# Reuse tracking of the value and gate buffers in the differential-attention stage, and the pace at which projection and attention steps are interleaved

A Trainium2 kernel in raw Bass, reviewed for correctness before it was run.

## The reference

~~~python
import math
import jax, jax.numpy as jnp
from jax import lax
import numpy as np
D_MODEL = 1024
BATCH = 1
SEQ = 512
DEPTH = 1
CHUNK = 64
N_ATTN_HEADS = 8
HEAD_DIM = 64
ATTN_WIDTH = N_ATTN_HEADS * HEAD_DIM
CONV_GROUPS = 8
CONV_WIDTH_CH = 512
CONV_K = 3
Q_BLOCK = 128
FFN_HIDDEN = int(math.ceil(8 * D_MODEL / 3 / 256) * 256)
RMS_EPS = 1e-6
_COLS = [ATTN_WIDTH, ATTN_WIDTH, ATTN_WIDTH, N_ATTN_HEADS,
         CONV_WIDTH_CH, CONV_WIDTH_CH, CONV_WIDTH_CH,
         D_MODEL, D_MODEL]
IN_COLS = sum(_COLS)
_SPLITS = list(np.cumsum(_COLS)[:-1])
def rmsnorm(x, g):
    xf = x.astype(jnp.float32)
    y = xf * lax.rsqrt(jnp.mean(xf * xf, axis=-1, keepdims=True) + RMS_EPS)
    return (y * g.astype(jnp.float32)).astype(x.dtype)
def causal_depthwise_conv(z, w):
    c = z.shape[-1]
    return lax.conv_general_dilated(
        z, w[:, None, :].astype(z.dtype), window_strides=(1,),
        padding=[(CONV_K - 1, 0)], dimension_numbers=("NWC", "WIO", "NWC"),
        feature_group_count=c)
def forgetting_attention(q, k, v, logf):
    s_len = q.shape[1]
    scale = 1.0 / math.sqrt(q.shape[-1])
    c = jnp.cumsum(logf, axis=1).transpose(0, 2, 1)
    outs = []
    for s0 in range(0, s_len, Q_BLOCK):
        s1 = s0 + Q_BLOCK
        logits = jnp.einsum("bqhd,bkhd->bhqk", q[:, s0:s1], k[:, :s1],
                            preferred_element_type=jnp.float32) * scale
        logits = logits + c[:, :, s0:s1, None] - c[:, :, None, :s1]
        qpos = jnp.arange(s0, s1)[:, None]
        kpos = jnp.arange(s1)[None, :]
        logits = jnp.where(kpos <= qpos, logits, -jnp.inf)
        p = jax.nn.softmax(logits, axis=-1)
        outs.append(jnp.einsum("bhqk,bkhd->bqhd", p.astype(v.dtype), v[:, :s1]))
    return jnp.concatenate(outs, axis=1)
def mixer(h, w_in, b_f, conv_w, w_branch, w_out):
    bsz, s_len, _ = h.shape
    proj = jnp.einsum("bsd,dn->bsn", h, w_in)
    q, k, v, f_logit, g_b, g_c, hc, gate_conv, gate_attn = jnp.split(proj, _SPLITS, axis=-1)
    ya = g_b * causal_depthwise_conv(g_c * hc, conv_w)
    shp = (bsz, s_len, N_ATTN_HEADS, HEAD_DIM)
    logf = jax.nn.log_sigmoid(f_logit.astype(jnp.float32) + b_f.astype(jnp.float32))
    yb = forgetting_attention(q.reshape(shp), k.reshape(shp), v.reshape(shp), logf)
    yb = yb.reshape(bsz, s_len, ATTN_WIDTH)
    ya_d = jnp.einsum("bsc,cd->bsd", ya, w_branch[0])
    yb_d = jnp.einsum("bsc,cd->bsd", yb, w_branch[1])
    merged = jax.nn.sigmoid(gate_conv) * ya_d + jax.nn.sigmoid(gate_attn) * yb_d
    return jnp.einsum("bsd,de->bse", merged, w_out)
def swiglu(h, w_gate_up, w_down):
    gu = jnp.einsum("bsd,df->bsf", h, w_gate_up)
    g, u = jnp.split(gu, 2, axis=-1)
    return jnp.einsum("bsf,fd->bsd", jax.nn.silu(g) * u, w_down)
def first_inputs(seed: int = 0) -> dict:
    key = jax.random.key(seed)
    ks = jax.random.split(key, 12)
    f32 = jnp.float32
    def nrm(k, shape, fan_in):
        return jax.random.normal(k, shape, f32) * (fan_in ** -0.5)
    def gain(k):
        return 1.0 + 0.05 * jax.random.normal(k, (DEPTH, D_MODEL), f32)
    return {
        "x": jax.random.normal(ks[0], (BATCH, SEQ, D_MODEL), f32),
        "norm_mix_pre": gain(ks[1]),
        "norm_mix_post": gain(ks[2]),
        "w_in": nrm(ks[3], (DEPTH, D_MODEL, IN_COLS), D_MODEL),
        "b_f": 2.0 + 0.5 * jax.random.normal(ks[4], (DEPTH, N_ATTN_HEADS), f32),
        "conv_w": nrm(ks[5], (DEPTH, CONV_K, CONV_WIDTH_CH), CONV_K),
        "w_branch": nrm(ks[6], (DEPTH, 2, ATTN_WIDTH, D_MODEL), ATTN_WIDTH),
        "w_out": nrm(ks[7], (DEPTH, D_MODEL, D_MODEL), D_MODEL),
        "norm_ffn_pre": gain(ks[8]),
        "norm_ffn_post": gain(ks[9]),
        "w_gate_up": nrm(ks[10], (DEPTH, D_MODEL, 2 * FFN_HIDDEN), D_MODEL),
        "w_down": nrm(ks[11], (DEPTH, FFN_HIDDEN, D_MODEL), FFN_HIDDEN),
    }
def first_block(x, norm_mix_pre, norm_mix_post, w_in, b_f, conv_w, w_branch, w_out,
              norm_ffn_pre, norm_ffn_post, w_gate_up, w_down):
    for l in range(DEPTH):
        h = rmsnorm(x, norm_mix_pre[l])
        m = mixer(h, w_in[l], b_f[l], conv_w[l], w_branch[l], w_out[l])
        x = x + rmsnorm(m, norm_mix_post[l])
        h = rmsnorm(x, norm_ffn_pre[l])
        f = swiglu(h, w_gate_up[l], w_down[l])
        x = x + rmsnorm(f, norm_ffn_post[l])
    return x
N_MIXERS = 2
EXPAND = 2
BRANCH = EXPAND * D_MODEL
EPS = 1e-6
DA_HEAD = 64
DA_HEADS = BRANCH // (2 * DA_HEAD)
DA_VDIM = 2 * DA_HEAD
S5_GROUP = 16
S5_GROUPS = BRANCH // S5_GROUP
S5_STATE = 64
S5_CHUNK = 128
DT_MIN = 1e-3
DT_MAX = 1e-1
def rms_norm(x, g):
    xf = x.astype(jnp.float32)
    y = xf * lax.rsqrt(jnp.mean(xf * xf, axis=-1, keepdims=True) + EPS)
    return (y * g.astype(jnp.float32)).astype(x.dtype)
def alibi_slopes(n_heads):
    return jnp.asarray(2.0 ** (-8.0 * np.arange(1, n_heads + 1) / n_heads), dtype=jnp.float32)
def lambda_init(layer_idx):
    return 0.8 - 0.6 * math.exp(-0.3 * layer_idx)
def diff_attention_layer(x, norm_g, w_in, q_norm_g, k_norm_g, lam_q1, lam_k1,
                         lam_q2, lam_k2, head_norm_g, w_out, layer_idx):
    b, s, _ = x.shape
    h = rms_norm(x, norm_g)
    q, k, v, z = jnp.split(h @ w_in, 4, axis=-1)
    q = rms_norm(q.reshape(b, s, DA_HEADS, 2, DA_HEAD), q_norm_g) * (DA_HEAD ** -0.5)
    k = rms_norm(k.reshape(b, s, DA_HEADS, 2, DA_HEAD), k_norm_g)
    v = v.reshape(b, s, DA_HEADS, DA_VDIM)
    f32 = jnp.float32
    lam_0 = lambda_init(layer_idx)
    lam = (jnp.exp(jnp.sum(lam_q1.astype(f32) * lam_k1.astype(f32)))
           - jnp.exp(jnp.sum(lam_q2.astype(f32) * lam_k2.astype(f32))) + lam_0)
    slopes = alibi_slopes(DA_HEADS)
    outs = []
    for blk in range(s // Q_BLOCK):
        q0 = blk * Q_BLOCK
        kv_len = q0 + Q_BLOCK
        qb = q[:, q0:kv_len]
        kb = k[:, :kv_len]
        vb = v[:, :kv_len]
        scores = jnp.einsum('bqhmd,bkhmd->bhmqk', qb, kb,
                            preferred_element_type=f32)
        dist = (jnp.arange(q0, kv_len)[:, None] - jnp.arange(kv_len)[None, :]).astype(f32)
        bias = jnp.where(dist >= 0, -slopes[:, None, None] * dist, -jnp.inf)
        probs = jax.nn.softmax(scores + bias[None, :, None], axis=-1)
        weights = probs[:, :, 0] - lam * probs[:, :, 1]
        outs.append(jnp.einsum('bhqk,bkhe->bqhe', weights.astype(v.dtype), vb))
    o = jnp.concatenate(outs, axis=1)
    o = rms_norm(o, head_norm_g) * (1.0 - lam_0)
    o = o.reshape(b, s, BRANCH) * jax.nn.silu(z)
    return x + o @ w_out
def _ssm_combine(e1, e2):
    a1r, a1i, b1r, b1i = e1
    a2r, a2i, b2r, b2i = e2
    return (a2r * a1r - a2i * a1i,
            a2r * a1i + a2i * a1r,
            a2r * b1r - a2i * b1i + b2r,
            a2r * b1i + a2i * b1r + b2i)
def s5_layer(x, norm_g, w_in, lam_re, lam_im, log_dt, b_re, b_im, c_re, c_im,
             d_skip, w_glu, b_glu, w_out):
    b, s, _ = x.shape
    f32 = jnp.float32
    h = rms_norm(x, norm_g)
    u, z = jnp.split(h @ w_in, 2, axis=-1)
    dt = jnp.exp(log_dt.astype(f32))[:, None]
    lr, li = lam_re.astype(f32), lam_im.astype(f32)
    mag = jnp.exp(lr * dt)
    ab_re, ab_im = mag * jnp.cos(li * dt), mag * jnp.sin(li * dt)
    den = lr * lr + li * li
    nr, ni = ab_re - 1.0, ab_im
    g_re = (nr * lr + ni * li) / den
    g_im = (ni * lr - nr * li) / den
    br, bi = b_re.astype(f32), b_im.astype(f32)
    bb_re = g_re[..., None] * br - g_im[..., None] * bi
    bb_im = g_re[..., None] * bi + g_im[..., None] * br
    cr, ci = c_re.astype(f32), c_im.astype(f32)
    n_chunks = s // S5_CHUNK
    ug = u.astype(f32).reshape(b, n_chunks, S5_CHUNK, S5_GROUPS, S5_GROUP)
    ug = jnp.moveaxis(ug, 1, 0)
    a_shape = (b, S5_CHUNK, S5_GROUPS, S5_STATE)
    a_re = jnp.broadcast_to(ab_re, a_shape)
    a_im = jnp.broadcast_to(ab_im, a_shape)
    def chunk_step(carry, u_c):
        h_re, h_im = carry
        bu_re = jnp.einsum('blgc,gpc->blgp', u_c, bb_re)
        bu_im = jnp.einsum('blgc,gpc->blgp', u_c, bb_im)
        acc_re, acc_im, st_re, st_im = lax.associative_scan(
            _ssm_combine, (a_re, a_im, bu_re, bu_im), axis=1)
        st_re = acc_re * h_re[:, None] - acc_im * h_im[:, None] + st_re
        st_im = acc_re * h_im[:, None] + acc_im * h_re[:, None] + st_im
        y = (jnp.einsum('blgp,gcp->blgc', st_re, cr)
             - jnp.einsum('blgp,gcp->blgc', st_im, ci))
        return (st_re[:, -1], st_im[:, -1]), y
    h0 = jnp.zeros((b, S5_GROUPS, S5_STATE), f32)
    _, ys = lax.scan(chunk_step, (h0, h0), ug)
    y = jnp.moveaxis(ys, 0, 1).reshape(b, s, BRANCH)
    y = y + d_skip.astype(f32) * u.astype(f32)
    y = jax.nn.gelu(y)
    y = y * jax.nn.sigmoid(y @ w_glu.astype(f32) + b_glu.astype(f32))
    y = y.astype(x.dtype) * jax.nn.silu(z)
    return x + y @ w_out
def second_inputs(seed: int = 0) -> dict:
    key = jax.random.key(seed)
    ks = jax.random.split(key, 32)
    nrm = jax.random.normal
    f32 = jnp.float32
    D, E, G, P, C = D_MODEL, BRANCH, S5_GROUPS, S5_STATE, S5_GROUP
    inp = {}
    inp['x'] = nrm(ks[0], (BATCH, SEQ, D), f32)
    inp['l0_norm_g'] = 1.0 + 0.02 * nrm(ks[1], (D,), f32)
    inp['l0_w_in'] = nrm(ks[2], (D, 4 * E), f32) * D ** -0.5
    inp['l0_q_norm_g'] = 1.0 + 0.02 * nrm(ks[3], (DA_HEAD,), f32)
    inp['l0_k_norm_g'] = 1.0 + 0.02 * nrm(ks[4], (DA_HEAD,), f32)
    inp['l0_lam_q1'] = 0.1 * nrm(ks[5], (DA_HEAD,), f32)
    inp['l0_lam_k1'] = 0.1 * nrm(ks[6], (DA_HEAD,), f32)
    inp['l0_lam_q2'] = 0.1 * nrm(ks[7], (DA_HEAD,), f32)
    inp['l0_lam_k2'] = 0.1 * nrm(ks[8], (DA_HEAD,), f32)
    inp['l0_head_norm_g'] = 1.0 + 0.02 * nrm(ks[9], (DA_VDIM,), f32)
    inp['l0_w_out'] = nrm(ks[10], (E, D), f32) * E ** -0.5
    inp['l1_norm_g'] = 1.0 + 0.02 * nrm(ks[11], (D,), f32)
    inp['l1_w_in'] = nrm(ks[12], (D, 2 * E), f32) * D ** -0.5
    n = jnp.arange(P, dtype=f32)
    inp['l1_lam_re'] = -0.5 + 0.01 * nrm(ks[13], (G, P), f32)
    inp['l1_lam_im'] = jnp.pi * n[None, :] + 0.01 * nrm(ks[14], (G, P), f32)
    inp['l1_log_dt'] = jax.random.uniform(ks[15], (G,), f32, math.log(DT_MIN), math.log(DT_MAX))
    inp['l1_b_re'] = nrm(ks[16], (G, P, C), f32) * (2.0 * C) ** -0.5
    inp['l1_b_im'] = nrm(ks[17], (G, P, C), f32) * (2.0 * C) ** -0.5
    inp['l1_c_re'] = nrm(ks[18], (G, C, P), f32) * (2.0 * P) ** -0.5
    inp['l1_c_im'] = nrm(ks[19], (G, C, P), f32) * (2.0 * P) ** -0.5
    inp['l1_d'] = 1.0 + 0.1 * nrm(ks[20], (E,), f32)
    inp['l1_w_glu'] = nrm(ks[21], (E, E), f32) * E ** -0.5
    inp['l1_b_glu'] = 0.01 * nrm(ks[22], (E,), f32)
    inp['l1_w_out'] = nrm(ks[23], (E, D), f32) * E ** -0.5
    return inp
def second_block(x, l0_norm_g, l0_w_in, l0_q_norm_g, l0_k_norm_g, l0_lam_q1, l0_lam_k1,
              l0_lam_q2, l0_lam_k2, l0_head_norm_g, l0_w_out,
              l1_norm_g, l1_w_in, l1_lam_re, l1_lam_im, l1_log_dt, l1_b_re, l1_b_im,
              l1_c_re, l1_c_im, l1_d, l1_w_glu, l1_b_glu, l1_w_out):
    mixers = [
        lambda h: diff_attention_layer(h, l0_norm_g, l0_w_in, l0_q_norm_g, l0_k_norm_g,
                                       l0_lam_q1, l0_lam_k1, l0_lam_q2, l0_lam_k2,
                                       l0_head_norm_g, l0_w_out, 0),
        lambda h: s5_layer(h, l1_norm_g, l1_w_in, l1_lam_re, l1_lam_im, l1_log_dt,
                           l1_b_re, l1_b_im, l1_c_re, l1_c_im, l1_d, l1_w_glu,
                           l1_b_glu, l1_w_out),
    ]
    for i in range(DEPTH):
        x = mixers[i % N_MIXERS](x)
    return x
def setup_inputs(seed=0):
    out = dict(first_inputs(seed))
    for name, value in second_inputs(seed + 1).items():
        if name != "x":
            out[name + "_2"] = value
    return out
def reference(
    x, norm_mix_pre, norm_mix_post, w_in, b_f, conv_w, w_branch, w_out, norm_ffn_pre,
    norm_ffn_post, w_gate_up, w_down, l0_norm_g_2, l0_w_in_2, l0_q_norm_g_2, l0_k_norm_g_2,
    l0_lam_q1_2, l0_lam_k1_2, l0_lam_q2_2, l0_lam_k2_2, l0_head_norm_g_2, l0_w_out_2,
    l1_norm_g_2, l1_w_in_2, l1_lam_re_2, l1_lam_im_2, l1_log_dt_2, l1_b_re_2, l1_b_im_2,
    l1_c_re_2, l1_c_im_2, l1_d_2, l1_w_glu_2, l1_b_glu_2, l1_w_out_2,
):
    x = first_block(
        x, norm_mix_pre, norm_mix_post, w_in, b_f, conv_w, w_branch, w_out, norm_ffn_pre,
        norm_ffn_post, w_gate_up, w_down,
    )
    return second_block(
        x, l0_norm_g_2, l0_w_in_2, l0_q_norm_g_2, l0_k_norm_g_2, l0_lam_q1_2, l0_lam_k1_2,
        l0_lam_q2_2, l0_lam_k2_2, l0_head_norm_g_2, l0_w_out_2, l1_norm_g_2, l1_w_in_2,
        l1_lam_re_2, l1_lam_im_2, l1_log_dt_2, l1_b_re_2, l1_b_im_2, l1_c_re_2, l1_c_im_2,
        l1_d_2, l1_w_glu_2, l1_b_glu_2, l1_w_out_2,
    )
_drawn_inputs = setup_inputs
def setup_inputs(seed=0):
    import zlib
    import numpy as np
    out = dict(_drawn_inputs(seed))
    spreads = {}
    factors = {'l0_norm_g_2': 5.251,
     'l0_q_norm_g_2': 8.0,
     'l0_k_norm_g_2': 8.0,
     'l0_lam_q1_2': 8.0,
     'l0_lam_k1_2': 8.0,
     'l0_lam_q2_2': 38.344,
     'l0_lam_k2_2': 30.376,
     'l0_head_norm_g_2': 25.613}
    for name, (base, spread) in spreads.items():
        noise = np.random.default_rng([zlib.crc32(name.encode()), seed]).standard_normal(out[name].shape)
        drawn = base * np.exp(spread * noise) if base else spread * noise
        out[name] = __import__('jax').numpy.asarray(drawn.astype(out[name].dtype))
    for name, factor in factors.items():
        out[name] = (out[name] * factor).astype(out[name].dtype)
    return out
~~~

## The kernel before

This version failed with a data race:

~~~text
RaceCondition: Single-core race (core 0)
READ(v2h0) without proper synchronization with prior op WRITE(v2h0) which is Activation instruction #671, but this READ is only synchronized with Activation instructions through #669.
Prior Instruction I-9034 : ACT Activation wait:S[dve_og]>=4 out=[dt.float32r@v2h0_set:[[1024, 128], [1, 256]]] in=[dt.float32@ps0_set:[[512, 128], [1, 256]], 0, 1, 0] func=ActivationFunctionType.Copy  update:S[act_v2]++1
Current Instruction I-4971 :  PE Matmult wait:S[dve_pt]>=39 out=[dt.float32@ps7_set:[[512, 128], [1, 128]]] in=[dt.float32r@v2h0_set+128:[[1024, 128], [1, 128]], dt.float32r@pth2_set:[[1280, 128], [1, 128]]] start_tensor_calc=True stop_tensor_calc=False tile_size=(128, 128) tile_position=(0, 0) 
~~~

Parts that the change does not touch are left out, as marked.

~~~python
from contextlib import ExitStack
import concourse.bass as bass
from concourse import mybir
F32 = mybir.dt.float32
F32R = mybir.dt.float32r
ACT = mybir.ActivationFunctionType
ALU = mybir.AluOpType
AX_X = mybir.AxisListType.X
P = 128
S = 512
D = 1024
TB = S // P
KD = D // P
FF = 2816
KF = FF // P
E2 = 2048
EPS = 1e-6
MASKED = -1e37
H1 = 8
H2 = 16
LAM0 = 0.2
QSEG = [0, 128, 384, 768]
KSEG = [0, 512, 896, 1152]
CAUSAL = 1280
C_Q, C_K, C_V, C_F, C_GB, C_GC, C_HC, C_SC, C_SA = 0, 512, 1024, 1536, 1544, 2056, 2568, 3080, 4104
class Queues:
    ENGINES = ("pe", "act", "dve", "pool", "sp")
# ... lines 28 to 31 left out
    def _sem(self, name):
        if name not in self.sems:
            self.sems[name] = self.ctx.enter_context(self.nc.semaphore(name))
# ... lines 35 to 71 left out
def build(nc, A, out, x1_d, x2_d, ot_d):
    with ExitStack() as ctx:
        q = Queues(nc, ctx)
        def sbuf(stack, name, shape, dt=F32):
            return stack.enter_context(nc.sbuf_tensor(name, shape, dt))
        banks = [Bank(ctx.enter_context(nc.psum_tensor(f"ps{i}", [P, 512], F32))) for i in range(8)]
        PJ, SB, TBK = banks[0:4], banks[4:6], banks[6:8]
# ... lines 79 to 191 left out
        HTH, HTL = (lambda k: hth[:, k, :]), (lambda k: htl[:, k, :])
# ... lines 193 to 226 left out
        def advance(gen, n):
            for _ in range(n):
                next(gen, None)
        def merge(a, na, b, nb):
            live, due = True, 0
            for _ in a:
# ... lines 233 to 622 left out
        def transposed(p, ready, kb, pth, ptl, pt_free):
# ... lines 624 to 633 left out
            return tr, z
        merge(proj_conv(), 48, attn1(), 8 * 10 + 5)
        mgh = lambda k: (kh if k < 4 else vh)[:, k % 4, :]
        mgl = lambda k: (kl if k < 4 else vl)[:, k % 4, :]
        YAH, YAL = (lambda k: yah[:, k, :]), (lambda k: yal[:, k, :])
        YBH, YBL = (lambda k: qh[:, k, :]), (lambda k: ql[:, k, :])
# ... lines 640 to 754 left out
        GUH, GUL = (lambda k: guh[:, k, :]), (lambda k: gul[:, k, :])
# ... lines 756 to 786 left out
        sq2, qn = [t[0] for t in sq2], [t[0] for t in qn]
        v2h, v2l = [t[1] for t in v2h], [t[1] for t in v2l]
        nm2 = sbuf(att, "nm2", [P, 16])
        ls2 = sbuf(att, "ls2", [P, 16])
        rl2 = sbuf(att, "rl2", [P, 16])
        rq = sbuf(att, "rq", [P, 3, 8])
        hn = sbuf(att, "hn", [P, 8])
        ot_v = ot_d.rearrange("(h p) s -> h p s", p=P)
        ot_stored = {}
        def ot_half(i, dst):
            half(4, 512, [(0, 4, 0, ot_v[4 * i:4 * i + 4].rearrange("h p s -> p h s"))], dst=dst,
                 after=lambda: [ot_stored[4 * i + k] for k in range(4)])
            return len(halves) - 1
        def wo_half(c, k):
            return half(4, 512, [(0, 4, 0, kview(w_out2, 4 * k, 4, 512 * c, 512))])
        n_last = len(halves) - 1
        n_ot, n_w2 = {}, {}
        n_ot[0] = ot_half(0, lambda: (flat(hth[:, 0:4, :]), flat(htl[:, 0:4, :]), halves[n_last - 1]["done"]))
        n_w2[0, 0] = wo_half(0, 0)
        n_ot[1] = ot_half(1, lambda: (flat(hth[:, 4:8, :]), flat(htl[:, 4:8, :]), halves[n_last]["done"]))
        n_w2[0, 1] = wo_half(0, 1)
        n_ot[2] = ot_half(2, lambda: (flat(qkh[0][:, :, :]), flat(qkl[0][:, :, :]), qk_used[6]))
        n_w2[0, 2] = wo_half(0, 2)
        for c, k in ((1, 0), (1, 1), (1, 2), (0, 3), (1, 3)):
            n_w2[c, k] = wo_half(c, k)
        halves[n_last]["pre"] = [n_ot[0], n_w2[0, 0]]
        halves[n_w2[0, 0]]["pre"] = [n_ot[1], n_w2[0, 1]]
        halves[n_w2[0, 1]]["pre"] = [n_ot[2], n_w2[0, 2]]
        def oth(k):
            return (hth[:, k, :] if k < 8 else qkh[0][:, k - 8, :] if k < 12 else
                    (x12[0][0][:], x12[0][1][:], qkh[1][:, 0, :], qkh[1][:, 1, :])[k - 12])
        def otl(k):
            return (htl[:, k, :] if k < 8 else qkl[0][:, k - 8, :] if k < 12 else
                    (x12[1][0][:], x12[1][1][:], qkl[1][:, 0, :], qkl[1][:, 1, :])[k - 12])
        qk_done2 = [[] for _ in range(8)]
        v_done2 = [[] for _ in range(8)]
        z_done2 = [[] for _ in range(8)]
        qk_used, v_used = {}, {}
        def ffn_read():
            assert halves[n_dn + 11]["done"]
            return [halves[n_dn + 11]["done"], junked[0]]
        qn_wait, qn_used = [], [None] * 3
        def qk_norm(g, tb, b, mm):
            s = tb % 3
            sq, x = sq2[s][:], qn[s][:]
            free = [qn_used[s], ffn_read()]
            a = q.do("act", "qsq", lambda e: e.activation(sq, b.t[:], ACT.Square), mm, free)
            r = rq[:, s, :]
            t = q.do("dve", "qss", lambda e: e.tensor_reduce(
                out=r, in_=sq.rearrange("p (a d) -> p a d", d=64), axis=AX_X, op=ALU.add), a, free)
            rs = rsqrt_mean(8, r, r, 64, t)
            rb = r.rearrange("p (a d) -> p a d", d=1).to_broadcast([P, 8, 64])
            qn_wait.append((g, tb, b, s, x, rb, rs, [mm, a, free]))
            if len(qn_wait) > 1:
                qk_scale(qn_wait[-2])
        def qk_scale(item):
            g, tb, b, s, x, rb, rs, m = item
            c = q.do("dve", "qn", lambda e: e.tensor_tensor(
                x.rearrange("p (a d) -> p a d", d=64), b.t[:].rearrange("p (a d) -> p a d", d=64), rb, ALU.mult), rs, m)
            b.free = [m[1], c]
            qn_done[g, tb] = q.do("pool", "qg", lambda e: e.tensor_tensor(x, x, gqk[:], ALU.mult), c, gp)
        qn_done = {}
        def qk_transpose():
            g, tb, _, s, x, _, _, _ = qn_wait.pop(0)
            b = next_t()
            q.wait("pe", b.free, qn_done[g, tb])
            for i in range(4):
                tr = q.do("pe", "qt" if i == 3 else None, lambda e, i=i: e.transpose(
                    b.t[:, P * i:P * i + P], x[:, P * i:P * i + P], ident[:]))
            bv = b.t[:].rearrange("p (i t) -> p i t", i=4)
            hi, lo = qkh[g % 2][:, :, P * tb:P * tb + P], qkl[g % 2][:, :, P * tb:P * tb + P]
            z = hi_lo("qk2", bv, hi, lo, tr, qk_used[g - 2] if g >= 2 else ffn_read())
            b.free = [z]
            qn_used[s] = [tr]
            qk_done2[g].append(z)
        def v_out(g, tb, b, mm):
            i2 = g % 2
            hi, lo, zz = v2h[i2][:, tb, :], v2l[i2][:, tb, :], zs[i2][:, tb, :]
            before = v_used[g - 2] if g >= 2 else att_free
            a = q.do("act", "v2", lambda e: e.activation(hi, b.t[:, 0:256], ACT.Copy), mm, before)
            t = q.do("act", "v2", lambda e: e.activation(zz, b.t[:, 256:512], ACT.Tanh, scale=0.5), mm, before)
            z = q.do("dve", "v2", lambda e: e.tensor_tensor(lo, b.t[:, 0:256], hi.bitcast(F32), ALU.subtract), a, t, mm,
                     before)
            z2 = q.do("dve", "v2", lambda e: e.scalar_tensor_tensor(zz, zz, 1.0, b.t[:, 256:512], ALU.add, ALU.mult), t,
                      mm)
            b.free = [z, z2]
            v_done2[g].append(z)
            z_done2[g].append(z2)
        def proj2(g):
            n = n_at + 4 * g
            if g == 0:
                order = [(i, tb) for tb in range(TB) for i in range(2)]
            else:
                order = [(i, tb) for i in range(2) for tb in range(TB)]
            for i, tb in order:
                mm = yield from unit(n + i, 16, PJ[tb], range(4), 0, True, HTH, HTL, 4 * i, i == 0, i == 1,
                                     tok=slice(P * tb, P * tb + P), ready=ht_marks[tb])
                if i == 1:
                    qk_norm(g, tb, PJ[tb], mm)
                    if tb >= 2:
                        qk_transpose()
                yield
            tail = [lambda: qk_scale(qn_wait[-1]), qk_transpose, qk_transpose]
            for i in range(2):
                for tb in range(TB):
                    mm = yield from unit(n + 2 + i, 16, PJ[tb], range(4), 0, True, HTH, HTL, 4 * i, i == 0, i == 1,
                                         tok=slice(P * tb, P * tb + P), ready=ht_marks)
                    if tail:
                        tail.pop(0)()
                    if i == 1:
                        v_out(g, tb, PJ[tb], mm)
                    yield
        px_used = [None] * 4
        pt_used2, og_used = [None], [None]
        ab_used, ab_done, ots_used = [None, None], {}, [None, None]
        sums2, mq2, pn2, pt2, og_done = {}, {}, {}, {}, {}
        ot_done = {}
        def alibi(h):
            s = h % 2
            slope = float(2.0 ** (-8.0 * (h + 1) / H2))
            ab_done[h] = q.do("pool", "ab", lambda e: e.tensor_scalar(ab[s][:], tab[:], slope, None, ALU.mult), c_tab,
                              ab_used[s], att_free)
        def scores2(h, qb):
            g, hh, s = h // 2, h % 2, h % 2
            i2 = g % 2
            n = P * (qb + 1)
            qs = slice(P * qb, n)
            cs = slice(QSEG[qb], QSEG[qb] + n)
            mx = []
            for m in range(2):
                r = slice(64 * m, 64 * m + 64)
                o = SB[m].t[:, 0:n]
                qhi, qlo = qkh[i2][r, hh, qs], qkl[i2][r, hh, qs]
                khi, klo = qkh[i2][r, 2 + hh, 0:n], qkl[i2][r, 2 + hh, 0:n]
                mx.append(mms(SB[m], [(o, qhi, khi, None), (o, qhi, klo, None), (o, qlo, khi, None)], True, True,
                              (qk_done2[g],)))
            mq2[h] = mx[1]
            for m in range(2):
                reduce_max(h, qb, m, mx[m], cs, n)
            ab_used[s] = SB[1].free
        def reduce_max(h, qb, m, mm, cs, n):
            s = h % 2
            o, sl = SB[m].t[:, 0:n], px[2 * s + m][:, cs]
            c = 8 * s + 2 * qb + m
            t = q.do("dve", "max", lambda e: e.tensor_tensor_reduce(
                out=sl, in0=o, in1=ab[s][:, 384 - P * qb:S], scale=-1.0, scalar=3e38, op0=ALU.add, op1=ALU.min,
                accum_out=nm2[:, c:c + 1]), mm, ab_done[h], px_used[2 * s + m], att_free)
            SB[m].free = [t]
            sums2[h, qb, m] = q.do("act", "exp", lambda e: e.activation(
                sl, sl, ACT.Exp, bias=nm2[:, c:c + 1], scale=-1.0, accum_out=ls2[:, c:c + 1]), t)
        def combine(h, qb):
            s = h % 2
            c = 8 * s + 2 * qb
            cs = slice(QSEG[qb], QSEG[qb] + P * (qb + 1))
            p0, p1 = px[2 * s][:, cs], px[2 * s + 1][:, cs]
            rr = q.do("dve", "rl", lambda e: e.reciprocal(rl2[:, c:c + 2], ls2[:, c:c + 2]), sums2[h, qb, 0],
                      sums2[h, qb, 1])
            rm = q.do("dve", "rl", lambda e: e.tensor_scalar(rl2[:, c + 1:c + 2], rl2[:, c + 1:c + 2], lam[:, 5:6], None,
                                                             ALU.mult), rr, lm)
            t = q.do("act", "p1", lambda e: e.activation(p1, p1, ACT.Copy, scale=rl2[:, c + 1:c + 2]), rm)
            pn2[h, qb] = q.do("dve", "pn", lambda e: e.scalar_tensor_tensor(p0, p0, rl2[:, c:c + 1], p1, ALU.mult,
                                                                            ALU.add), t, rr)
            px_used[2 * s + 1] = pn2[h, qb]
        def turn2(h, kb):
            s = h % 2
            px_used[2 * s], pt2[h, kb] = transposed(px[2 * s], lambda qb: pn2[h, qb], kb, pth2, ptl2,
                                                    [pt_used2[0], att_free])
        def times_v2(h):
            g, hh = h // 2, h % 2
            i2 = g % 2
            vc = slice(P * hh, P * hh + P)
            b = next_t()
            q.wait("pe", b.free)
            for qb in range(TB):
                o = b.t[:, P * qb:P * qb + P]
                tr = []
                for kb in range(qb + 1):
                    ks = slice(KSEG[kb] + P * (qb - kb), KSEG[kb] + P * (qb - kb) + P)
                    tr += [(o, pth2[:, ks], v2h[i2][:, kb, vc], pt2[h, kb]), (o, ptl2[:, ks], v2h[i2][:, kb, vc], None),
                           (o, pth2[:, ks], v2l[i2][:, kb, vc], None)]
                mm = mms(b, tr, True, True, (v_done2[g],))
            pt_used2[0] = mm
            free = [og_used[0], att_free]
            a = q.do("act", "hsq", lambda e: e.activation(og[:].rearrange("p a d -> p (a d)"), b.t[:], ACT.Square), mm,
                     free)
            t = q.do("dve", "hss", lambda e: e.tensor_reduce(out=hn[:, 0:4], in_=og[:], axis=AX_X, op=ALU.add), a, free)
            rs = rsqrt_mean(4, hn[:, 0:4], hn[:, 4:8], P, t)
            og_wait.append((h, b, mm, rs, t, vc))
        og_wait = []
        def gate():
            if not og_wait:
                return
            h, b, mm, rs, t, vc = og_wait.pop()
            g = h // 2
            for qb in range(TB):
                z = q.do("dve", "og", lambda e, qb=qb: e.scalar_tensor_tensor(
                    og[:, qb, :], b.t[:, P * qb:P * qb + P], hn[:, 4 + qb:5 + qb], zs[g % 2][:, qb, vc], ALU.mult,
                    ALU.mult), rs, mm, t, z_done2[g])
            b.free = [z]
            og_done[h] = z
            v_used[g] = [mm, z]
        def turn_out(h):
            s = h % 2
            b = next_t()
            q.wait("pe", b.free, og_done[h])
            for qb in range(TB):
                tr = q.do("pe", "ot" if qb == TB - 1 else None, lambda e, qb=qb: e.transpose(
                    b.t[:, P * qb:P * qb + P], og[:, qb, :], ident[:]))
            og_used[0] = [tr, og_done[h]]
            if h < 12:
                a = q.do("act", "ot", lambda e: e.activation(ots[s][:], b.t[:], ACT.Copy, scale=gh[:, 1:2]),
                         tr, ots_used[s], gp, att_free)
                b.free = [a]
                ots_used[s] = q.dma("act", f"ot{s}", ot_v[h], ots[s][:], a)
                ot_stored[h] = ots_used[s]
            else:
                ot_done[h] = hi_lo("ot", b.t[:], oth(h), otl(h), tr, gp, qk_used[7] if h >= 14 else qn_used,
                                   scale=gh[:, 1:2])
                b.free = [ot_done[h]]
        def slot(h):
            now, last, out = h < H2, 1 <= h <= H2, 2 <= h
            if h + 1 < H2:
                alibi(h + 1)
            if now:
                scores2(h, 0)
                yield
            if last:
                combine(h - 1, 3)
            gate()
            if now:
                scores2(h, 1)
                combine(h, 0)
                yield
            if out:
                turn_out(h - 2)
                yield
            if last:
                turn2(h - 1, 0)
                yield
                turn2(h - 1, 1)
                yield
            if now:
                scores2(h, 2)
                combine(h, 1)
                yield
            if last:
                turn2(h - 1, 2)
                yield
                turn2(h - 1, 3)
                yield
            if now:
                scores2(h, 3)
                combine(h, 2)
                if h % 2 == 1:
                    qk_used[h // 2] = mq2[h]
                yield
            if last:
                times_v2(h - 1)
                yield
        def slots(a, b):
            for h in range(a, b):
                yield from slot(h)
        def w2_units(c, k, tbs=range(TB)):
            ready = [halves[n_ot[k]]["lo"][i] for i in range(4)] if k < 3 else [ot_done[12 + i] for i in range(4)]
            for tb in tbs:
                mm = yield from out_unit(n_w2[c, k], (PJ, SB + TBK)[c][tb], oth, otl, 4 * k, k == 0, k == 3, tb,
                                         ready=ready)
                if k == 3:
                    y_out(c, tb, mm)
                yield
        def w2_first():
            for k in range(3):
                yield from w2_units(0, k)
            yield from w2_units(1, 0, range(2))
        att_free = []
        ht_marks.clear()
        gen = proj2(0)
        block_end(n_dn + 10, False, m0, GUH, GUL, 12, None, x1_v, x1_stored, x2_v,
                  [xf[0][:], xf[1][:], flat(gul_f[:, 20:22, :]), flat(gul_f[:, 10:12, :])],
                  [lambda: gu_done[-1], lambda: gu_done[-2], lambda: halves[n_dn + 6]["done"],
                   lambda: halves[n_dn + 9]["done"]],
                  [tf[0][:], tf[1][:], flat(gul_f[:, 8:10, :])], [gu_done[-2:], gu_done[-2:],
                                                                             halves[n_dn + 9]["done"]],
                  guh_f[:, 20, :], gpost_f[:], g1f, gpre_f[:], g2f, x2_stored, gen, (2, 4))
        advance(gen, 10)
        att_free += [ht_marks, x2_stored, junked[0], halves[n_at + 1]["done"]]
        finish(gen)
        alibi(0)
        for g in range(7):
            merge(proj2(g + 1), 64, slots(2 * g, 2 * g + 2), 20)
        o_v = out[0].rearrange("(t p) d -> t p d", p=P)
        def x_back():
            for tb in range(TB):
                xb.append(q.dma("act", f"x2{tb}", xo[tb], x2_v[tb], x2_stored, px_used[0] if tb == 3 else v_used[6]))
        xb, out_sent = [], []
        def y_out(c, tb, mm):
            cs = slice(512 * c, 512 * c + 512)
            bk = (PJ, SB + TBK)[c][tb]
            a = q.do("dve", "y", lambda e: e.tensor_tensor(xo[tb][:, cs], xo[tb][:, cs], bk.t[:], ALU.add), mm, xb[tb])
            out_sent.append(q.dma("sp", "out", o_v[tb][:, cs], xo[tb][:, cs], a))
        def last_slots():
            yield from slots(14, 17)
            x_back()
            yield from slots(17, 18)
        merge(w2_first(), 28, last_slots(), 27)
        finish(w2_units(1, 0, range(2, 4)))
        for c, k in ((1, 1), (1, 2), (0, 3), (1, 3)):
            finish(w2_units(c, k))
        q.wait("sp", out_sent[-1])
        q.wait("sp", x1_stored, x2_stored, ots_used)
        att.close()
        block = ctx.enter_context(nc.Block())
        @block.tensor
        def _(e):
            for f in q.prog["pe"]:
                f(e)
        @block.scalar
        def _(e):
            for f in q.prog["act"]:
                f(e)
        @block.vector
        def _(e):
            for f in q.prog["dve"]:
                f(e)
        @block.gpsimd
        def _(e):
            for f in q.prog["pool"]:
                f(e)
        @block.sync
        def _(e):
            for f in q.prog["sp"]:
                f(e)
NAMES = ["x", "norm_mix_pre", "norm_mix_post", "w_in", "b_f", "conv_w", "w_branch", "w_out", "norm_ffn_pre",
         "norm_ffn_post", "w_gate_up", "w_down", "l0_norm_g_2", "l0_w_in_2", "l0_q_norm_g_2", "l0_k_norm_g_2",
         "l0_lam_q1_2", "l0_lam_k1_2", "l0_lam_q2_2", "l0_lam_k2_2", "l0_head_norm_g_2", "l0_w_out_2"]
def kernel(**inputs):
    import numpy as np
    import concourse.bacc as bacc
    from concourse.bass_utils import run_bass_kernel_spmd
    nc = bacc.Bacc("TRN2", target_bir_lowering=False, num_devices=1)
    arrays, A = {}, {}
    for name in NAMES:
        a = np.ascontiguousarray(inputs[name])
        arrays[f"in_{name}"] = a
        A[name] = nc.dram_tensor(f"in_{name}", a.shape, F32, kind="ExternalInput").ap()
    out = nc.dram_tensor("out_dram", (1, S, D), F32, kind="ExternalOutput").ap()
    x1_d = nc.dram_tensor("x1_dram", (S, D), F32, kind="Internal").ap()
    x2_d = nc.dram_tensor("x2_dram", (S, D), F32, kind="Internal").ap()
    ot_d = nc.dram_tensor("ot_dram", (E2, S), F32, kind="Internal").ap()
    build(nc, A, out, x1_d, x2_d, ot_d)
    r = run_bass_kernel_spmd(nc, [arrays], core_ids=[0])
    return r.results[0]["out_dram"]
~~~

## The change

The projection of head pair g+1 is emitted interleaved with the attention slots of pair g, and it refills the value and gate tiles that pair g-1 used. The change publishes the release mark `v_used[g]` only when the second head of a pair has been gated. It also gives `merge` a count of 32 projection steps instead of 64, so the 20 slot steps spread over the whole projection and the release mark exists before `v_out` asks for it.

~~~diff
--- before.py
+++ after.py
@@ -983,9 +983,10 @@
                     og[:, qb, :], b.t[:, P * qb:P * qb + P], hn[:, 4 + qb:5 + qb], zs[g % 2][:, qb, vc], ALU.mult,
                     ALU.mult), rs, mm, t, z_done2[g])
             b.free = [z]
             og_done[h] = z
-            v_used[g] = [mm, z]
+            if h % 2 == 1:
+                v_used[g] = [mm, z]
         def turn_out(h):
             s = h % 2
             b = next_t()
             q.wait("pe", b.free, og_done[h])
@@ -1072,9 +1073,9 @@
         att_free += [ht_marks, x2_stored, junked[0], halves[n_at + 1]["done"]]
         finish(gen)
         alibi(0)
         for g in range(7):
-            merge(proj2(g + 1), 64, slots(2 * g, 2 * g + 2), 20)
+            merge(proj2(g + 1), 32, slots(2 * g, 2 * g + 2), 20)
         o_v = out[0].rearrange("(t p) d -> t p d", p=P)
         def x_back():
             for tb in range(TB):
                 xb.append(q.dma("act", f"x2{tb}", xo[tb], x2_v[tb], x2_stored, px_used[0] if tb == 3 else v_used[6]))
~~~

## The check

The check is the build for the chip, then a run in the instruction-level simulator with its race detector on. The run must end, and the outputs must be finite and agree with the reference within bounds. The ways it can end:

A. it passes
B. a data race: two accesses to the same memory (SBUF, PSUM or DRAM) that nothing orders, a PSUM bank conflict among them
C. a semaphore race: a wait that different increments can meet, or an increment or clear that is not ordered with a wait and can change what the wait sees
D. deadlock or hang: instructions wait on each other for ever, whether the build finds the cycle, the simulator stops, or the run times out
E. NaN or inf turns up in an output or on the way
F. wrong values: finite, but they differ from the reference by more than the check allows
G. a read of memory that was never written or still holds another tile's data, or an access out of bounds
H. the build refuses the kernel: no space, an operand or instruction that the hardware rules do not allow, or a check of the builder such as low-precision accumulation
I. the chip stops the program with an error

## The review, before the run

**Release of v2h, v2l and zs (highest risk).** `v_out(g)` writes set `g % 2` after `before = v_used[g - 2]`. The readers are `times_v2` on PE and the `og` operations in `gate()` on DVE, for both heads of pair g-2.

The old mark came from either head. The reported write waits `dve_og>=4`, which is the four increments of head 0 only, while the racing read (`v2h0_set+128`) belongs to head 1. With the new `if h % 2 == 1`, the mark holds the second head's `mm` and `z`. The first head's reads precede these on the same in-order queues, so one mark covers both.

**Does the key exist when it is read?** A late `gate` would now raise a KeyError during the build, so the step counts matter.
- A full slot has 10 yields. In merge g, `times_v2(2g-1)` is step 10 and its `gate` is step 12.
- `proj2` has 16 units. `v_out(g+1, 0)` sits in unit 13, before that unit's closing yield.
- The body of `unit` is not shown. `merge(w2_first(), 28, ...)` over 14 out-units implies two yields per unit there.
- The race report fits two yields as well. With 64, 25 yields give 25·20/64 = 7.8 slot steps, so the write lands next to `turn2(1, 2)` and `turn2(1, 3)`. That matches a write only two activations past what PE had observed.
- One yield per unit would have put the write so early that PE was already ordered after it. Three would have put it several activations later.
- With 32, 25·20/32 = 15.6, so 15 or 16 steps are done, and step 12 is past under either rounding.
- This repeats for g = 1 to 6. Merge 0 writes set 1 under `att_free`.

**PSUM banks from `next_t`.** `times_v2` holds a bank whose `b.free` is refreshed only in the later `gate`. Two other `next_t` calls in that window would reuse it with a stale mark.
- The `qk_transpose` calls come after 13, 15, 19 and 21 yields. That is slot steps 8, 9, 11, 13 rounded down, or 9, 10, 12, 14 rounded up.
- The window runs from step 10 to step 12. At most one call falls inside, and it takes the other bank.
- Merge 0 has 4 + 9 = 13 steps. Its last transpose may follow `times_v2(0)`, which is again one call. The next merge makes none before its step-2 gate.
- This window is tight, and the old pace did not exercise it.

**qkh and qkl.** `qk_transpose` waits `qk_used[g - 2]`, set in the previous merge. `scores2` waits `qk_done2[g]`, complete before its merge begins. Safe.

**PJ banks and qn tiles.** `qk_scale` releases each PJ bank before its next unit, and `qn_used[s]` is set before slot `s` returns. This order is internal to `proj2` and does not depend on pace.

**px, og, ots, nm2, ls2, rl2.** Until the tail, all are used only by slots, whose internal order is unchanged.

**Tail.** `x_back` reads `v_used[6]`, set by `gate` for head 13 in slot 15, before `slots(14, 17)` ends. `px_used[0]` is head 14's last transpose. `ot_stored[8..11]` and `qk_used[6]` are complete after merge 6. The last merge counts 10 + 10 + 6 + 1 = 27 steps, as written.

**Deadlock and semaphores.** Every wait names an operation already emitted, and each engine runs in emission order, so no cycle can form. Increment counts per queue are unchanged.

**Numerics, shapes, space.** No operand, dtype or allocation changes. Tanh is used for the gate, and the differential weights are combined as before.

**Least trusted place:** the pairing of 32 with the yields of `proj2`, since both the dictionary lookup and the `next_t` window depend on it. Next is the code after the old failure point, which that run never reached.

Chances: A 78%, B 9%, C 2%, D 2%, E 1%, F 4%, G 1%, H 3%, I 0%.

Forecast: A.

## The result

The version passed the check.

## Why

**What the failed run fixes.** The racing write waited `S[dve_og]>=4`. The `og` operation runs four times per head, so four increments are head 0 of pair 0 alone. The racing read is at `v2h0_set+128`, the column half of head 1 (`vc = slice(P * hh, P * hh + P)`). So `v_out(2, ...)` took `v_used[0]` while it still described head 0, and refilled set 0 before head 1 had read it.

**What orders refill and reads now.** `if h % 2 == 1:` lets only the second head publish `[mm, z]`. `mm` ends the second head's matmuls on `v2h` and `v2l`. `z` ends its `og` reads of `zs`. The first head's reads were issued earlier on the same two engines. DVE is a strict FIFO, and the Trainium skill's page "PSUM — Partial Sum Buffer" says matmuls start and complete in program order, so one mark covers the pair. By the same count, the wait for pair 0 becomes eight `og` increments (this value is not printed).

**Why the key exists in time.** In merge g, `times_v2(2g-1)` is slot step 10, and its `gate` falls in step 12. The first `v_out(g+1, ...)` sits in unit 13 of `proj2`. With two yields per unit that is after 25 yields:
- at 64: 25·20/64 = 7.8 steps, before the gate of the second head;
- at 32: 25·20/32 = 15.6 steps, after it.

The pass decides the existence question whatever the yield count is. A missing `v_used[g - 2]` would have been a KeyError in the build, and all of `proj2(2)` to `proj2(7)` were built.

**How the two edits relate.**
- Guard at the old pace: by the count above, the lookup at 7.8 steps finds no key and the build stops (not run).
- New pace without the guard: by the same count, `gate` has already replaced head 0's mark with head 1's, so the refill would probably be ordered (not run).

The pace moves the release ahead of the request. The guard makes a request that comes too early fail in the build instead of quietly using half a release.

**Transpose banks.** `times_v2` takes a bank with `next_t()`, but `b.free` is renewed only in the later `gate`. Two further `next_t()` calls in between would, if the two `TBK` banks alternate, hand the bank out on a stale mark, and PE would write over sums still to be read. At the new pace the `qk_transpose` calls come after 13, 15, 19 and 21 yields, which is 8.1, 9.4, 11.9 and 13.1 steps. Under either rounding only one call falls between steps 10 and 12. The race detector found nothing there.

**End of the kernel.** `x_back` reads `v_used[6]`. Head 13 sets it in slot 15, inside `slots(14, 17)`, so the key exists and stands for both heads of the pair.

**Not settled.** The bodies of `merge`, `unit` and `next_t` are left out. The two yields per unit and the exact rounding are inferred, and neither edit was run alone.

## On a chip

No run on a chip is shown. The ordering above is carried by semaphore waits and in-order engines in the code, so it does not lean on simulated timing, but numerics stay open: the Trainium skill's page "ScalarE: Activation LUTs" reports a measured `exp` error of up to 165 ULP, and nothing shown says how closely the simulator models that.

## The review in hindsight

The forecast was right. The deciding step was to put both sides on one scale: `gate` of the second head in slot step 12 against the first `v_out` after 25 yields, giving 7.8 steps at the old count and 15.6 at the new one. Reading `dve_og>=4` as exactly one head's four increments tied that count to the recorded failure.

The search for a second effect of the pace was also sound. It found the window between `times_v2` and `gate` in which a transpose bank carries a stale `b.free`, and counted the calls that land in it.

There are two small weaknesses. The two yields per unit rest on the argument of `merge(w2_first(), 28, ...)` and on the look of the race report; the remarks on what one or three yields "would have" done were not counted out, though the same formula (3.75 and 11.9 steps) does not contradict them. The review noted that a late `gate` would now raise a KeyError, but it did not say that by its own numbers the new pace alone already makes the lookup find the second head's mark.

## What to carry to other kernels

When several readers share a buffer, publish its release mark only after the last of them, and check that the mark covers the readers on every engine; a mark that each reader overwrites can let a refill wait on too few increments, as `dve_og>=4` showed here. When a change alters how two instruction streams are interleaved, count in steps where each mark is set and where it is looked up. Recount also every bank whose free mark is renewed later than its use, since a new pace can put other allocations into that gap.
